# A change to a kernel

A Trainium2 kernel in raw Bass. Each change is traced through the code before it is run; then its result is given, and at the end why.

## The inputs

From the reference program:

~~~python
D_MODEL = 1024
BATCH = 1
SEQ = 256
DEPTH = 2
GRID_W = 64
CTX_LEN = 256
NORM_EPS = 1e-6
N_MOD = 6
HEAD_DIM = 64
N_Q_HEADS = 8
N_KV_HEADS = 2
GROUP = N_Q_HEADS // N_KV_HEADS
ATTN_W = N_Q_HEADS * HEAD_DIM
KV_W = N_KV_HEADS * HEAD_DIM
Q_BLOCK = 128
ROPE_THETA = 10000.0
HYENA_W = D_MODEL // 4
HYENA_SHORT = 3
HYENA_BANDS = 16
HYENA_EMB = 1 + 2 * HYENA_BANDS
HYENA_FFN = 64
HYENA_FAST_DECAY = 0.3
HYENA_SLOW_DECAY = 1.5
HYENA_TARGET = 1e-2
CONF_W = D_MODEL // 4
CONF_K = 31
N_BRANCH = 3
K_OFF = ATTN_W
HY_OFF = K_OFF + 2 * KV_W
CF_OFF = HY_OFF + 3 * HYENA_W
G_OFF = CF_OFF + 2 * CONF_W
IN_W = G_OFF + N_BRANCH * D_MODEL
N_EXPERTS = 16
N_GROUPS = 4
TOPK_GROUPS = 1
TOP_K = 2
EXPERT_FF = D_MODEL // 2
kernel_name = "hybrid_gated_attn_hyena_conformer_moe"
F32 = jnp.float32
~~~

The reference program's inputs, by name, type and shape:

~~~text
x: float32 [1, 256, 1024]
c: float32 [1, 1024]
ctx: float32 [1, 256, 1024]
c_ctx: float32 [1024]
w_mod: float32 [2, 1024, 6144]
b_mod: float32 [2, 6144]
g_norm1: float32 [2, 1024]
g_norm2: float32 [2, 1024]
w_in: float32 [2, 1024, 5120]
q_norm: float32 [2, 64]
k_norm: float32 [2, 64]
hy_short_w: float32 [2, 3, 768]
hy_short_b: float32 [2, 768]
hy_w1: float32 [2, 33, 64]
hy_b1: float32 [2, 64]
hy_w2: float32 [2, 64, 64]
hy_b2: float32 [2, 64]
hy_w3: float32 [2, 64, 512]
hy_freq: float32 [2, 64]
hy_bias: float32 [2, 256]
cf_dw_w: float32 [2, 31, 256]
cf_dw_b: float32 [2, 256]
cf_ln_g: float32 [2, 256]
cf_ln_b: float32 [2, 256]
p_attn: float32 [2, 512, 1024]
p_hyena: float32 [2, 256, 1024]
p_conv: float32 [2, 256, 1024]
w_out: float32 [2, 1024, 1024]
w_router: float32 [1024, 16]
b_router: float32 [16]
w_exp_gate: float32 [2, 16, 1024, 512]
w_exp_up: float32 [2, 16, 1024, 512]
w_exp_down: float32 [2, 16, 512, 1024]
~~~

## The kernel

This version passes the check below. Parts that the changes do not touch are left out, as marked.

~~~python
import math
from contextlib import ExitStack
import numpy as np
import concourse.bass as bass
from concourse import mybir
def shape_constants(seq, hyena_w):
    f = np.float32
    half, quarter = 32, 16
    t = np.arange(seq)
    inv = 10000.0 ** (-np.arange(0, half, 2) / half)
    row, col = (t // 64)[:, None] * inv, (t % 64)[:, None] * inv
    ang = np.concatenate([row, row, col, col], axis=-1).T
# ... lines 13 to 42 left out
def hybrid_backbone(nc, A, out):
    f32, f32r, i32 = mybir.dt.float32, mybir.dt.float32r, mybir.dt.int32
    ALU, ACT, AX = mybir.AluOpType, mybir.ActivationFunctionType, mybir.AxisListType
    MUL, ADD, SUB = ALU.mult, ALU.add, ALU.subtract
    P = 128
    SEQ, D = A["x"].shape[1], A["x"].shape[2]
    DEPTH, NE, FF = A["w_mod"].shape[0], A["w_exp_gate"].shape[1], A["w_exp_gate"].shape[3]
    KT = D // P
    TOK = 2 * SEQ
# ... lines 52 to 58 left out
    PI = 3.1415925
    LAYER_SEMS = (
# ... lines 61 to 72 stand in the diff
        "zr", "vec_in", "fil_in", "fil2_in", "spill",
    )
    units = [("mod", j) for j in range(16)]
    for j in range(8):
        units += [("in", j), ("mod", 16 + j)]
    FIRST_GATE = len(units)
    units += [("gate", 4 + j) for j in range(4)] + [("proj_h", 0)]
    units += [("gate", j) for j in range(4)] + [("proj_a", 0), ("proj_a", 1)]
    units += [("gate", 8 + j) for j in range(4)] + [("proj_c", 0)]
    units += [("out", j) for j in range(4)]
    NU = len(units)
    at = {u: n for n, u in enumerate(units)}
    n_tiles = {"mod": 1, "in": 2, "gate": 2, "proj_h": 8, "proj_a": 4, "proj_c": 8, "out": 2}
    first_tile, total = [], 0
    for kind, _ in units:
        first_tile.append(total)
        total += n_tiles[kind]
    def unit_source(l, n):
        kind, j = units[n]
        if kind == "mod":
            return A["w_mod"][l, :, j * UW:(j + 1) * UW].rearrange("(k p) n -> p k n", p=P)
        if kind in ("in", "gate"):
# ... lines 95 to 98 left out
        if kind == "proj_c":
            return A["p_conv"][l].rearrange("(k p) n -> p k n", p=P)
        if kind == "proj_a":
            return A["p_attn"][l, :, j * 512:(j + 1) * 512].rearrange("(k p) n -> p k n", p=P)
        return A["w_out"][l, :, j * UW:(j + 1) * UW].rearrange("(k p) n -> p k n", p=P)
    def unit_view(buf, n):
        k = {"proj_h": 2, "proj_c": 2, "proj_a": 4}.get(units[n][0], KT)
        return buf[:, :].rearrange("p (k n) -> p k n", k=k)
# ... lines 107 to 113 stand in the diff
        base = [-(-nc.sbuf_base // 64) * 64]
        LIMIT = nc.sbuf_usable_end
        def at_byte(name, shape, dt, off):
            size = 4 * int(np.prod(shape[1:]))
            assert off + size <= LIMIT, (name, off + size - LIMIT)
            return nc.alloc_sbuf_tensor_at(name, shape, dt, offset=off)
# ... lines 120 to 132 left out
        headmean, before = keep("headmean", [P, P]), keep("before", [P, P])
# ... lines 134 to 142 left out
        rsq = keep("rsq", [P, 4, NH])
# ... lines 144 to 148 left out
        R1, R2, R3, R4 = region(16), region(16), region(16), region(16)
        R5, R6, R7, R8 = region(8), region(8), region(8), region(8)
        R9, RK, RV = region(12), region(4), region(2)
        K = 1024
        xT = at_byte("xT", [P, KT, TOK], f32, R7)
        h_hi, h_lo = at_byte("h_hi", [P, KT, TOK], f32r, R1), at_byte("h_lo", [P, KT, TOK], f32r, R2)
# ... lines 155 to 163 left out
        rs = at_byte("rs", [P, TOK], f32, R5 + 6 * K)
        hn = at_byte("hn", [P, 2, TOK], f32, R6)
        hm = at_byte("hm", [P, 2, TOK], f32, R6 + 4 * K)
        feat = at_byte("feat", [33, SEQ], f32, CONV)
        fw1, fw2 = at_byte("fw1", [33, 64], f32, CONV + K), at_byte("fw2", [64, 64], f32, CONV + K + 256)
        fh = at_byte("fh", [64, 2, SEQ], f32, CONV + 2 * K)
        fw3 = at_byte("fw3", [64, 512], f32, RV)
        hfil = at_byte("hfil", [P, 2, 512], f32, R9 + 4 * K)
        habs = at_byte("habs", [P, 2, 512], f32, R9 + 8 * K)
        hrow_d = at_byte("hrow_d", [1, SEQ], f32, R3)
        decay = at_byte("decay", [P, 2, 512], f32, R4)
        fwd0 = at_byte("fwd0", [P, 2, 2, SEQ], f32, R4 + 4 * K)
        hinv = at_byte("hinv", [P, 512], f32, R4 + 8 * K)
        hs = at_byte("hs", [P, 2, SEQ], f32, R4 + 10 * K)
        hd = at_byte("hd", [P, 2, SEQ], f32, R4 + 12 * K)
        H = at_byte("H", [P, 2, 2, SEQ], f32, R9)
        zraw = at_byte("zraw", [P, 4, TOK], f32, R3)
        zsq = at_byte("zsq", [P, 4, TOK], f32, R3 + 8 * K)
# ... lines 182 to 185 left out
        krs = at_byte("krs", [P, TOK], f32, R6 + 6 * K)
# ... lines 187 to 196 left out
        oh_hi, oh_lo = at_byte("oh_hi", [P, 2, TOK], f32r, R7), at_byte("oh_lo", [P, 2, TOK], f32r, R7 + 4 * K)
        gsig = at_byte("gsig", [P, 2, TOK], f32, R3 + 12 * K)
        probs = at_byte("probs", [P, 3, 512], f32, R9)
        pT = at_byte("pT", [P, 3, 512], f32, R9 + 6 * K)
        oa_hi, oa_lo = at_byte("oa_hi", [P, 4, TOK], f32r, R5), at_byte("oa_lo", [P, 4, TOK], f32r, R6)
        csq = at_byte("csq", [P, 2, TOK], f32, R9)
        crs = at_byte("crs", [P, TOK], f32, R9 + 4 * K)
# ... lines 204 to 207 left out
        wr = at_byte("wr", [P, KT, NE], f32, R9)
# ... lines 209 to 221 left out
        pick = at_byte("pick", [P, 4, P], f32r, R4 + 8 * K)
# ... lines 223 to 239 left out
        x_spill = nc.dram_tensor("x_spill", (P, KT * TOK), f32, kind="Internal").ap()
# ... lines 241 to 244 left out
        def sem(l, name):
            if name in LAYER_SEMS:
                return sems[name]
            if (l, name) not in sems:
                sems[l, name] = ctx.enter_context(nc.semaphore(f"{name}_{l}"))
            return sems[l, name]
        class Program:
            def __init__(self, eng, name):
                self.eng, self.steps, self.count = eng, sem("all", name), 0
# ... lines 254 to 267 left out
        def _(sp):
            def load(l, name, dst, src):
                sp.dma_start(dst, src).then_inc(sem(l, name), 16)
            for name, t in (("c_ident", ident), ("c_ones", ones), ("c_headmean", headmean), ("c_before", before),
                            ("c_iota", iota), ("c_rot", rot), ("c_headsum", headsum), ("c_fold", fold),
                            ("c_first", first), ("c_cos", cosT), ("c_sin", sinT)):
                load("all", "const_in", t[:, :], A[name])
            for l in range(DEPTH):
                def unit(n):
                    if n >= RING:
                        sp.wait_ge(sem(l, "hi"), n - RING + 1)
                        sp.wait_ge(sem(l, "lo"), n - RING + 1)
                    sp.dma_start(unit_view(stage[n % RING], n), unit_source(l, n)).then_inc(sem(l, f"w{n % RING}"), 16)
                T = span(l)
# ... lines 282 to 288 stand in the diff
                        if l == 0:
                            sp.wait_ge(sem("all", "xt_act"), 4)
                            sp.wait_ge(sem("all", "xt_dve"), 4)
                        load(l, "fil2_in", decay[:, :, :], A["c_decay"])
                        load(l, "fil2_in", fwd0[:, :, :, :], A["c_fwd"])
                        load(l, "spill", x_spill, xT[:, :, :].rearrange("p k n -> p (k n)"))
                    if l == 0 and n == at["in", 1]:
                        sp.wait_ge(sem("all", "zeros"), 1)
                        for b in range(NE + 1, NI + 1):
                            load("all", "y_zeroed", y_rows[b * P:(b + 1) * P, :], zero_rows[:, :])
                    if n == at["in", 3]:
                        sp.wait_ge(sem(l, "spill"), 16)
                        sp.wait_ge(sem(l, "h_lo"), KT)
                        load(l, "tab_in", fwd[:, :, :, :], A["c_fwd"])
                        load(l, "tab_in", inv[:, :, :, :], A["c_inv"])
                sp.wait_ge(sem(l, "lo"), NU)
# ... lines 305 to 311 stand in the diff
                    sp.dma_start(estage(j).rearrange("p (k n) -> p k n", k=nr // P), src).then_inc(S(f"ew{j}"), 16)
                def y_out(i):
                    sp.wait_ge(S("e_yev"), i + 1)
                    sp.dma_start(y_rows[bass.ds(i * P, P), :], yrow[:, :]).then_inc(S("y_out"), 16)
# ... lines 316 to 323 left out
                sp.wait_ge(S("rows"), 2 * (T // P))
                sp.wait_ge(S("items_ok"), 1)
# ... lines 326 to 334 left out
                sp.sem_inc(sem("all", "engine_done"), 1)
                sp.wait_ge(sem("all", "layer_done"), l + 1)
            sp.wait_ge(sem("all", "rows_out"), 2 * 16)
        @block.gpsimd
        def _(pool):
            def load(l, name, dst, src):
                pool.dma_start(dst, src).then_inc(sem(l, name), 16)
            for l in range(DEPTH):
                T = span(l)
# ... lines 344 to 357 stand in the diff
                    if t == 0:
# ... lines 359 to 366 left out
                pool.sem_inc(sem("all", "engine_done"), 1)
        @block.scalar
        def _(act):
            a = Program(act, "act_steps")
            def fn(out_, in_, f, **kw):
                return nc.scalar.activation(out_, in_, f, **kw)
            def load(l, name, dst, src):
                act.dma_start(dst, src).then_inc(sem(l, name), 16)
            for l in range(DEPTH):
# ... lines 376 to 379 left out
                def split(n):
                    act.wait_ge(S(f"w{n % RING}"), 16 * (n // RING + 1))
                    if n >= RING:
                        act.wait_ge(S("zr"), first_tile[n - RING + 1])
                    fn(whi[n % RING][:, :], stage[n % RING][:, :], ACT.Copy).then_inc(S("hi"), 1)
                def tile_ready(m):
                    act.wait_ge(S("zr"), m + 1)
                def z(m):
# ... lines 388 to 394 stand in the diff
                act.wait_ge(sem(l, "vec_zero"), 1)
                rows = [(0, A["b_mod"][l].rearrange("(r p) -> r p", p=P)), (48, A["g_norm1"][l].rearrange("(r p) -> r p", p=P)),
                        (56, A["g_norm2"][l].rearrange("(r p) -> r p", p=P)),
                        (64, A["hy_short_w"][l].rearrange("k (c p) -> (k c) p", p=P)),
                        (82, A["hy_short_b"][l].rearrange("(r p) -> r p", p=P)), (88, A["cf_dw_b"][l].rearrange("(r p) -> r p", p=P)),
                        (90, A["cf_ln_g"][l].rearrange("(r p) -> r p", p=P)), (92, A["cf_ln_b"][l].rearrange("(r p) -> r p", p=P))]
                for r0, src in rows:
                    load(l, "vec_in", vrow1[r0:r0 + src.shape[0], :], src)
# ... lines 403 to 417 left out
                if l == 0:
                    act.wait_ge(sem("all", "c_in"), 32)
                    fn(crow_s[:, :], crow[:, :], ACT.Silu).then_inc(sem("all", "c_silu"), 1)
                    act.wait_ge(sem("all", "cT"), 1)
                    act.wait_ge(sem("all", "cst_zero"), 1)
                    fn(cst[:, :, 0:2], bank[1][:, 0:16].rearrange("p (s k) -> p k s", s=2), ACT.Copy).then_inc(sem("all", "c_hi"), 1)
                    for k in range(0, KT, 2):
                        act.wait_ge(sem("all", "xt"), k + 1)
                        fn(xT[:, k, :], bank[k][:, :], ACT.Copy).then_inc(sem("all", "xt_act"), 1)
                def squares(k0, k1):
                    for k in range(k0, k1):
# ... lines 429 to 432 left out
                        fn(sq[:, k % 2, 0:T], xT[:, k, 0:T], ACT.Square).then_inc(S("n2_sq"), 1)
                split(0)
                split(1)
                for n, (kind, j) in enumerate(units):
# ... lines 437 to 449 left out
                    if n in (0, 1):
                        for k in range(4 * n, 4 * n + 4):
                            if l == 0:
                                act.wait_ge(sem("all", "xt_dve" if k % 2 else "xt_act"), k // 2 + 1)
                            fn(sq1[:, k, :], xT[:, k, :], ACT.Square).then_inc(S("n1_sq"), 1)
# ... lines 455 to 458 left out
                    if 0 <= n - H_SLOT < KT:
                        k = n - H_SLOT
                        act.wait_ge(S("hn"), k + 1)
                        if k >= 2:
                            act.wait_ge(S("h_lo"), k - 1)
                        for s in range(2):
                            c = slice(s * SEQ, (s + 1) * SEQ)
                            fn(hm[:, k % 2, c], hn[:, k % 2, c], ACT.Identity, scale=amp[:, 0, k, s:s + 1],
                               bias=modT[:, 2 * k + s:2 * k + s + 1]).then_inc(S("hm"), 1)
                        act.wait_ge(S("hm"), 2 * (k + 1))
                        fn(h_hi[:, k, :], hm[:, k % 2, :], ACT.Copy).then_inc(S("h_hi"), 1)
                    if kind == "in" and j < 2:
                        for t in range(2):
# ... lines 472 to 475 left out
                            fn(zsq[:, i, 0:T], zraw[:, i, 0:T], ACT.Square).then_inc(S("q_sq"), 1)
# ... lines 477 to 490 stand in the diff
                        act.wait_ge(S(f"zf{m % 2}"), m // 2 + 1)
# ... lines 492 to 500 stand in the diff
                        for t in range(2):
# ... lines 502 to 504 left out
                                act.wait_ge(S("short"), i - 3)
# ... lines 506 to 511 stand in the diff
                    if kind == "in" and j >= 6:
# ... lines 513 to 520 left out
                    if n == at["mod", 23]:
                        for t in range(2):
                            act.wait_ge(S("hy_o"), t + 1)
                            fn(oh_hi[:, t, 0:T], hyo[:, t, 0:T], ACT.Copy).then_inc(S("oh_hi"), 1)
                    i = n - HEAD0
                    if 1 <= i <= NH:
                        act.wait_ge(S("pT"), NF * (i - 1) + 1)
                        if i >= 2:
                            act.wait_ge(S("pv"), i - 1)
                        fn(pT[:, 0, :], bank[5][:, :], ACT.Copy).then_inc(S("pT_act"), 1)
                    if kind == "gate":
                        for t in range(2):
                            tile_ready(m + t)
                            g = 2 * (j % 4) + t
                            if n < at["gate", 0] and j == 4 and t == 0:
                                act.wait_ge(S("glu_ok"), 2)
                                act.wait_ge(S("oh_lo"), 2)
# ... lines 538 to 542 left out
                    if 1 <= i <= NH and NS == 2:
                        act.wait_ge(S("pT"), NF * i)
                        fn(pT[:, 2, :], bank[5][:, :], ACT.Copy).then_inc(S("pT_act"), 1)
                    if 0 <= i < NH:
                        act.wait_ge(S("nmax"), i + 1)
                        if i >= 1:
                            act.wait_ge(S("pT"), NF * i)
                        for c in range(T // P):
                            src = bank[2 + c][:, :] if c < 2 else bank[4][:, (c - 2) * 256:(c - 1) * 256]
                            dst = probs[:, c, :] if c < 2 else probs[:, 2, (c - 2) * 256:(c - 1) * 256]
                            ins = fn(dst, src, ACT.Exp, bias=small[:, 4 + c:5 + c], scale=rsq[:, c, i:i + 1],
                                     accum_out=small[:, 8 + c:9 + c])
                            ins.then_inc(S("exp"), 1)
                    if 1 <= i <= NH:
                        if i % 2 == 0:
                            act.wait_ge(S("pv"), i)
                            fn(oa_hi[:, i // 2 - 1, 0:T], bank[7][:, 0:T], ACT.Copy).then_inc(S("oa_hi"), 1)
                    if n == at["gate", 8]:
# ... lines 561 to 566 stand in the diff
                            fn(co[:, t, 0:T], conv[:, t, 0:T], ACT.Silu, scale=vec[:, 90 + t:91 + t],
                               bias=vec[:, 92 + t:93 + t]).then_inc(S("cf_o"), 1)
                            act.wait_ge(S("cf_o"), t + 1)
                            fn(oc_hi[:, t, 0:T], co[:, t, 0:T], ACT.Copy).then_inc(S("oc_hi"), 1)
                    if kind == "proj_c":
# ... lines 572 to 575 left out
                act.wait_ge(S("mean_sq"), 5)
                fn(rs[:, 0:T], rs[:, 0:T], ACT.Sqrt).then_inc(S("root"), 1)
                for k in range(KT):
                    act.wait_ge(S("hn"), KT + k + 1)
# ... lines 580 to 591 left out
                act.wait_ge(S("hi"), NU)
                act.wait_ge(S("zr"), total)
                act.sem_inc(S("e_hi"), EW)
                act.sem_inc(S("y_out"), 16)
                def esplit(i, j):
                    act.wait_ge(S(f"ew{j}"), (i + 1) * 16)
                    act.wait_ge(S("e_used"), i * EW + j + 1)
                    fn(half_unit(whi, j % EP), estage(j), ACT.Copy).then_inc(S("e_hi"), 1)
                def gathered(i):
                    act.wait_ge(S("e_used"), i * EW - 4 + EP)
# ... lines 602 to 635 left out
                act.sem_inc(sem("all", "engine_done"), 1)
                if l == DEPTH - 1:
                    for t in range(2):
                        act.wait_ge(sem("all", "orow_ok"), 2 * (t + 1))
                        act.dma_start(out[0, t * P:(t + 1) * P, :], orow[:, t, :]).then_inc(sem("all", "rows_out"), 16)
                    act.wait_ge(sem("all", "rows_out"), 32)
        @block.vector
        def _(dve):
            v = Program(dve, "dve_steps")
            V = nc.vector
            def tt(o, x, y, op):
                return V.tensor_tensor(o, x, y, op)
# ... lines 648 to 651 left out
            V.memset(cst[:, :, :].bitcast(f32), 0.0).then_inc(sem("all", "cst_zero"), 1)
            V.memset(zero_rows[:, :], 0.0).then_inc(sem("all", "zeros"), 1)
            v.then(V.memset(glu[:, :, :, :], 0.0))
            dve.wait_ge(sem("all", "const_in"), 11 * 16)
            for l in range(DEPTH):
# ... lines 657 to 661 left out
                def split(n):
                    dve.wait_ge(S("hi"), n + 1)
                    if n >= RING:
                        dve.wait_ge(S("zr"), first_tile[n - RING + 1])
                    tt(wlo[n % RING][:, :], stage[n % RING][:, :], whi[n % RING][:, :].bitcast(f32), SUB).then_inc(S("lo"), 1)
                def tile_ready(m):
                    dve.wait_ge(S("zr"), m + 1)
# ... lines 669 to 672 left out
                def modulation(half):
                    lo_, hi_ = (0, 32) if half == 0 else (32, 96)
                    dve.wait_ge(S("modcol"), 8 if half == 0 else 24)
                    b = vec[:, lo_ // 2:hi_ // 2].unsqueeze(2).to_broadcast([P, (hi_ - lo_) // 2, 2])
                    v.then(tt(modT[:, lo_:hi_].rearrange("p (c s) -> p c s", s=2), bank[7][:, lo_:hi_].rearrange("p (c s) -> p c s", s=2), b, ADD))
                    sc = (16, 64)[half]
                    g = vec[:, 48 + 8 * half:56 + 8 * half].unsqueeze(2).to_broadcast([P, KT, 2])
                    src = modT[:, sc:sc + 16].rearrange("p (k s) -> p k s", s=2)
                    v.then(ts(amp[:, half, :, :], src, 1.0, None, ADD))
                    v.then(tt(amp[:, half, :, :], amp[:, half, :, :], g, MUL))
# ... lines 683 to 685 left out
                def inverse_rms(name, T_, bnk):
                    dve.wait_ge(S(f"{name}_stat"), KT)
                    ts(rs[:, 0:T_], bnk[:, 0:T_], 1.0 / D, EPS, MUL, ADD).then_inc(S("mean_sq"), 1)
                    dve.wait_ge(S("root"), 1 if name == "n1" else 5)
# ... lines 690 to 696 stand in the diff
                def vectors():
                    dve.wait_ge(S("vecT"), 1)
# ... lines 699 to 701 left out
                if l == 0:
                    dve.wait_ge(sem("all", "c_hi"), 1)
                    tt(cst[:, :, 2:4], bank[1][:, 0:16].rearrange("p (s k) -> p k s", s=2), cst[:, :, 0:2].bitcast(f32), SUB).then_inc(sem("all", "c_lo"), 1)
                    for k in range(1, KT, 2):
                        dve.wait_ge(sem("all", "xt"), k + 1)
                        V.tensor_copy(xT[:, k, :], bank[k][:, :]).then_inc(sem("all", "xt_dve"), 1)
# ... lines 708 to 729 left out
                split(0)
                split(1)
# ... lines 732 to 738 stand in the diff
                    if n in (1, 3):
                        sine_argument(n // 2)
                    if n == 5:
                        dve.wait_ge(S("fil2_in"), 32)
# ... lines 743 to 749 stand in the diff
                            v.then(tt(hfil[:, t, :], hfil[:, t, :], hinv[:, :], MUL))
                        v.then(V.memset(hfil[0:1, 0, SEQ:2 * SEQ], 0.0))
                        v.step(tt(hs[:, :, :], hfil[:, :, 0:SEQ], hfil[:, :, SEQ:2 * SEQ], ADD))
# ... lines 753 to 774 stand in the diff
                            dve.wait_ge(S(f"zf{(m + t) % 2}"), (m + t) // 2 + 1)
                            if i == 0:
                                dve.wait_ge(S("h_lo"), KT)
                            ts(q[:, i, 0:T], zraw[:, i, 0:T], vcol(94), None, MUL).then_inc(S("q_g"), 1)
                    if n == Q_SLOT:
                        dve.wait_ge(S("q_stat"), 1)
# ... lines 781 to 786 stand in the diff
                            dve.wait_ge(S("q_rot"), 4)
                            dve.wait_ge(S("q_g"), i + 1)
                            v.then(tt(ropet[:, i % 2, :], bank[2 + i // 2][:, (i % 2) * SEQ:(i % 2 + 1) * SEQ], sinT[:, :], MUL))
                            v.then(tt(q[:, i, 0:SEQ], q[:, i, 0:SEQ], cosT[:, :], MUL))
                            tt(q[:, i, 0:SEQ], q[:, i, 0:SEQ], ropet[:, i % 2, :], ADD).then_inc(S("q_ok"), 1)
# ... lines 792 to 802 stand in the diff
                        v.then(tt(kraw[:, 0:SEQ], kraw[:, 0:SEQ], ropet[:, 0, :], ADD))
                        if l == 0:
                            dve.wait_ge(sem("all", "y_zeroed"), (NI - NE) * 16)
# ... lines 806 to 846 left out
                    if n == at["mod", 23]:
                        for t in range(2):
                            dve.wait_ge(S("y_hy"), t + 1)
                            tt(hyo[:, t, 0:T], bank[5 + t][:, 0:T], zhy[:, t, 0:T], MUL).then_inc(S("hy_o"), 1)
                            dve.wait_ge(S("oh_hi"), t + 1)
                            tt(oh_lo[:, t, 0:T], hyo[:, t, 0:T], oh_hi[:, t, 0:T].bitcast(f32), SUB).then_inc(S("oh_lo"), 1)
                        modulation(1)
                        dve.sem_inc(S("mod_done"), 1)
                    if kind in ("proj_h", "proj_a", "proj_c"):
                        mg = first_tile[at["gate", {"proj_h": 7, "proj_a": 3, "proj_c": 11}[kind]]]
                        for t in range(2):
                            dve.wait_ge(S(f"zf{(mg + t) % 2}"), (mg + t) // 2 + 1)
                        for t in range(n_tiles[kind]):
# ... lines 860 to 863 left out
                            if kind == "proj_h":
                                tt(merged[:, g, 0:T], gates[:, g, 0:T], zt, MUL).then_inc(free, 1)
                                dve.wait_ge(free, (m + t) // 2 + 1)
                                dve.sem_inc(S("mg_h"), 1)
                            else:
# ... lines 869 to 874 stand in the diff
                        if i >= 2:
                            dve.wait_ge(S("pv"), i - 1)
                        V.tensor_copy(pT[:, 1, :], bank[6][:, :]).then_inc(S("pT_dve"), 1)
                    if 0 <= i < NH:
# ... lines 879 to 884 left out
                        stt(small[:, 4:4 + NT], small[:, 0:NT], -1.0, rsq[:, 0:NT, i], MUL, MUL).then_inc(S("nmax"), 1)
                        dve.wait_ge(S("exp"), NT * (i + 1))
                        v.then(V.reciprocal(small[:, 12:12 + NT], small[:, 8:8 + NT]))
                        for c in range(NT):
                            p_ = probs[:, c, :] if c < 2 else probs[:, 2, (c - 2) * 256:(c - 1) * 256]
                            ts(p_, p_, small[:, 12 + c:13 + c], None, MUL).then_inc(S("probs"), 1)
# ... lines 891 to 897 stand in the diff
                        if taps_done == 31:
                            dve.sem_inc(S("conv_ok"), 1)
                    if n == at["gate", 8]:
# ... lines 901 to 903 left out
                    if n == at["gate", 9]:
                        dve.wait_ge(S("cf_var"), 1)
                        ts(crs[:, 0:T], bank[6][:, 0:T], 1.0 / 256, EPS, MUL, ADD).then_inc(S("mean_sq"), 1)
                        dve.wait_ge(S("root"), 4)
                        v.then(V.reciprocal(crs[:, 0:T], crs[:, 0:T]))
                        for t in range(2):
                            tt(conv[:, t, 0:T], conv[:, t, 0:T], crs[:, 0:T], MUL).then_inc(S("cf_n"), 1)
                    if n == at["gate", 10]:
                        for t in range(2):
# ... lines 913 to 919 stand in the diff
                            for s in range(NS):
                                c = slice(s * SEQ, (s + 1) * SEQ)
                                ins = stt(xT[:, k, c], z(m + t)[:, c], shift(2, k, s), xT[:, k, c], MUL, ADD)
# ... lines 923 to 926 left out
                for k in range(KT):
                    if k >= 2:
                        dve.wait_ge(S("h2"), NS * (k - 1))
                    tt(hn[:, k % 2, 0:T], xT[:, k, 0:T], rs[:, 0:T], MUL).then_inc(S("hn"), 1)
                W = NT * NE
                dve.wait_ge(sem("all", "b_in"), 16)
# ... lines 933 to 999 left out
                ts(items_i[0:1, NI:NI + 1], end[0:1, NE - 1:NE], -1.0, None, ADD).then_inc(S("items_ok"), 1)
# ... lines 1001 to 1015 left out
                dve.wait_ge(S("lo"), NU)
                dve.wait_ge(S("zr"), total)
                dve.sem_inc(S("e_lo"), EW)
                def esplit(i, j):
                    dve.wait_ge(S("e_hi"), i * EW + j + 1 + EW)
                    dve.wait_ge(S("e_used"), i * EW + j + 1)
                    tt(half_unit(wlo, j % EP), estage(j), half_unit(whi, j % EP).bitcast(f32), SUB).then_inc(S("e_lo"), 1)
                def picks(i, col):
# ... lines 1024 to 1031 stand in the diff
                    dve.wait_ge(S("e_used"), i * EW - 4 + EP)
                    V.tensor_copy(xg_lo[:, 4 * c:4 * c + 4, :].rearrange("p k n -> p (k n)"), bank[4 + c][:, :]).then_inc(S("xg_lo"), 1)
                def item(i, more):
# ... lines 1035 to 1039 left out
                    dve.wait_ge(S("e_used"), i * EW + 8 + EP)
# ... lines 1041 to 1044 left out
                    tt(a_lo[:, :, :].rearrange("p k n -> p (k n)"), bank[0][:, :], a_hi[:, :, :].rearrange("p k n -> p (k n)").bitcast(f32), SUB).then_inc(S("a_lo"), 1)
# ... lines 1046 to 1053 left out
                dve.wait_ge(S("items_ok"), 1)
# ... lines 1055 to 1063 left out
                dve.sem_inc(S("rows_ok"), 1)
                for t in range(NT):
# ... lines 1066 to 1073 left out
                    for k in range(KT):
# ... lines 1075 to 1077 left out
                        stt(xT[:, k, c_], bank[b][:, (k % 4) * P:(k % 4 + 1) * P], shift(5, k, s), xT[:, k, c_], MUL, ADD).then_inc(S("x_moe"), 1)
                dve.wait_ge(S("x_moe"), NT * KT)
                dve.sem_inc(S("moe_x"), 1)
                if l < DEPTH - 1:
                    dve.wait_ge(sem("all", "engine_done"), 4 * (l + 1))
                    dve.sem_clear(range(numbers[0], numbers[-1] + 1)).then_inc(sem("all", "layer_done"), 1)
                else:
                    for t in range(2):
                        for c in range(2):
                            dve.wait_ge(sem("all", "oT"), 2 * t + c + 1)
                            V.tensor_copy(orow[:, t, c * 512:(c + 1) * 512], bank[2 * t + c][:, :]).then_inc(sem("all", "orow_ok"), 1)
                    dve.sem_inc(sem("all", "layer_done"), 1)
        @block.tensor
        def _(pe):
# ... lines 1092 to 1094 left out
            pe.wait_ge(sem("all", "const_in"), 11 * 16)
            for l in range(DEPTH):
                T = span(l)
                NS = seqs(l)
                NF = 3 if NS == 2 else 2
                NT = T // P
# ... lines 1101 to 1107 stand in the diff
                    T_(bank[6][:, NVEC1:NVEC1 + NVEC2], vrow2[0:NVEC2, :], NVEC2).then_inc(S("vecT"), 1)
                if l == 0:
                    vectors()
                    pe.wait_ge(sem("all", "c_silu"), 1)
                    T_(bank[1][:, 0:16], crow_s[:, :], 16).then_inc(sem("all", "cT"), 1)
                    pe.wait_ge(sem("all", "x_in"), 32)
# ... lines 1114 to 1117 left out
                            pe.wait_ge(sem("all", "c_lo"), 1)
                        for t in range(4):
                            ins = T_(bank[k][:, t * P:(t + 1) * P], xrow[:, t, k * P:(k + 1) * P])
                        ins.then_inc(sem("all", "xt"), 1)
                    pe.wait_ge(sem("all", "xt_act"), 4)
                    pe.wait_ge(sem("all", "xt_dve"), 4)
# ... lines 1124 to 1132 left out
                def mod_columns(jj):
                    mm = first_tile[at["mod", jj]]
                    pe.wait_ge(S(f"zf{mm % 2}"), mm // 2 + 1)
                    if jj == 8:
                        pe.wait_ge(S("mod_done"), 1)
# ... lines 1138 to 1146 left out
                for n, (kind, j) in enumerate(units):
# ... lines 1148 to 1153 left out
                            pe.wait_ge(sem("all", "c_lo"), 1)
# ... lines 1155 to 1174 left out
                    if kind in ("proj_h", "proj_a", "proj_c"):
# ... lines 1176 to 1178 left out
                        for t in range(n_tiles[kind]):
# ... lines 1180 to 1183 left out
                            ins.then_inc(S("zr"), 1)
# ... lines 1185 to 1210 left out
                    if n == 6:
                        pe.wait_ge(S("f_abs"), 2)
# ... lines 1213 to 1219 stand in the diff
                            for t in range(2):
                                MM(o, fwd0[:, 0, t, f * P:(f + 1) * P], hs[:, t, :], start=(t == 0), stop=False)
                            MM(o, ones[0:1, :], hrow_d[:, :], start=False, stop=True)
# ... lines 1223 to 1227 left out
                    if n == Q_SLOT:
                        pe.wait_ge(S("q_sq"), 4)
                        for i in range(4):
                            for t in range(NT):
                                c = t * NH + 2 * i
                                ins = MM(bank[6][:, c:c + 2], zsq[:, i, t * P:(t + 1) * P], headsum[:, :], start=True, stop=True)
                        ins.then_inc(S("q_stat"), 1)
                        for i in range(4):
                            pe.wait_ge(S("q_g"), i + 1)
                            MM(bank[2 + i // 2][:, (i % 2) * SEQ:(i % 2 + 1) * SEQ], rot[:, :], q[:, i, 0:SEQ], start=True, stop=True).then_inc(S("q_rot"), 1)
                    if n == K_SLOT:
                        pe.wait_ge(S("k_sq"), 1)
                        pe.wait_ge(S("H_ok"), 1)
                        MM(bank[4][:, :], headmean[:, :], ksq[:, :], start=True, stop=True).then_inc(S("k_stat"), 1)
                        mv = first_tile[at["in", 2]] + 1
# ... lines 1243 to 1249 left out
                    if n == U_SLOT:
                        pe.wait_ge(S("v_ok"), 1)
                        pe.wait_ge(S("q_ok"), 4)
# ... lines 1253 to 1305 left out
                    if 1 <= i <= NH:
                        if NS == 2:
                            pe.wait_ge(S("pT_act"), NS * (i - 1) + 1)
# ... lines 1309 to 1311 left out
                            ins.then_inc(S("pT"), 1)
                        h = i - 1
                        if h % 2 == 0:
                            if h == 0:
                                pe.wait_ge(S("mod_done"), 2)
# ... lines 1317 to 1320 left out
                        pe.wait_ge(S("pT_act"), NS * (i - 1) + 1)
                        pe.wait_ge(S("pT_dve"), i)
                        for kt in range(4):
                            ins = MM(o[:, 0:SEQ], vv(kt), pT[:, kt // 2, (kt % 2) * 256:(kt % 2 + 1) * 256], start=(kt == 0), stop=(kt == 3))
                        if NS == 2:
                            pe.wait_ge(S("pT_act"), NS * i)
                            for kt in range(2):
                                ins = MM(o[:, SEQ:TOK], vv(2 + kt), pT[:, 2, kt * 256:(kt + 1) * 256], start=(kt == 0), stop=(kt == 1))
                        ins.then_inc(S("pv"), 1)
                    if n == at["gate", 8]:
# ... lines 1331 to 1334 left out
                    if n == at["gate", 9]:
                        pe.wait_ge(S("cf_sq"), 2)
                        for t in range(2):
# ... lines 1338 to 1344 stand in the diff
                        ins = MM(bank[0][:, t * NE:(t + 1) * NE], h2T[:, k, t * P:(t + 1) * P], wr[:, k, :], start=(k == 0), stop=(k == KT - 1))
# ... lines 1346 to 1352 left out
                pe.wait_ge(S("routed"), 1)
# ... lines 1354 to 1361 left out
                ins.then_inc(S("places"), 1)
                pe.wait_ge(S("row_lo"), 2 * NT)
                pe.sem_inc(S("e_used"), EP)
                pe.sem_inc(S("g_lo"), 2)
                pe.wait_ge(S("items_ok"), 1)
                last = pe.value_load(items_i[0:1, NI:NI + 1], min_val=NE - 1, max_val=NI - 1)
                def gather(i, q0, q1):
                    for q_ in range(q0, q1):
# ... lines 1370 to 1372 left out
                        if q_ == 0:
                            pe.wait_ge(S("pick"), i + 1)
# ... lines 1375 to 1427 left out
                pe.sem_inc(sem("all", "engine_done"), 1)
# ... lines 1429 to 1434 left out
                            ins.then_inc(sem("all", "oT"), 1)
# ... lines 1436 to 1457 left out
~~~

## The check

Each version is built for the chip and then run in the instruction-level simulator with its race detector on. The run must end, and the outputs must be finite and agree with the reference within bounds. A version can fail by a data race, a semaphore race, a deadlock, NaN or inf, wrong values, a read of memory that it has not written, or a refusal by the build. The simulator fills memory that was never written with NaN and refuses most reads of bytes that still belong to an earlier tile. The race detector takes semaphore waits and drains, with what follows from them, as order. Queue order serves between TensorE's matmuls and transposes, except in the row-tile case below; on another engine it does not order a compute instruction's write after an earlier compute instruction's read, whatever the distance. It also counts as data races, when nothing orders them, two engines on one PSUM bank and 32-partition quadrant, reads included; two matmuls from different row tiles of one tiling mode into one bank and quadrant; and two Pool instructions in which different Q7 cores both read or both write the same 16 partitions, the cores being counted from each operand's start partition. A wait on an engine's compute instruction covers its earlier compute instructions. Most reads of SBUF or PSUM bytes last written under another tensor's name are refused, padding included.

## Change 1, to the kernel above

~~~diff
--- before.py
+++ after.py
@@ -61,12 +61,12 @@
         "hn", "mean_sq", "root",
         "H_ok", "U", "Y", "aT", "a_hi", "a_lo", "act_a", "affin", "cf_mean", "cf_n", "cf_o",
         "cf_sq", "cf_var", "cf_xc", "comb0", "combT", "combined", "conv_ok", "e_hi", "e_lo",
-        "e_used", "e_yev", "down_free", "ew0", "ew1", "ew2", "ew3", "ew4", "ew5", "ew6", "ew7", "ew8", "ew9", "ew10", "ew11",
+        "e_used", "e_yev", "ew0", "ew1", "ew2", "ew3", "ew4", "ew5", "ew6", "ew7", "ew8", "ew9", "ew10", "ew11",
         "exp", "f_abs", "f_arg", "f_mm", "f_raw", "f_sd", "f_sin",
         "g_hi", "g_lo", "glu_free", "glu_ok", "h2", "h_hi", "h_lo", "hi",
         "hm", "hy_o", "k_g", "k_ok", "k_rot", "k_sq", "k_stat", "lo", "logits", "m_hi",
         "m_lo", "mg_a", "mg_c", "mg_h", "mod_done", "modcol", "moe_x", "n1_sq", "n1_stat", "n2_sq", "n2_stat", "nmax", "oa_hi", "oa_lo", "oc_hi", "oc_lo",
-        "oh_hi", "oh_lo", "pT", "pT_act", "pT_dve", "pick", "pick_t", "places", "probs", "pv", "q_g", "q_ok", "q_rot", "q_sq", "q_stat", "items_ok", "routed",
+        "oh_hi", "oh_lo", "pT", "pT_act", "pT_dve", "pick", "places", "probs", "pv", "q_g", "q_ok", "q_rot", "q_sq", "q_stat", "items_ok", "routed",
         "row_hi", "row_lo", "rows", "rows_ok", "score", "short", "silu", "tab_in", "u", "uT",
         "u_act", "u_dve", "v_ok", "vecT", "vec_ok", "vec_zero", "vrows", "w0", "w1", "w2",
         "x_moe", "xg_hi", "xg_lo", "y_hy", "y_out", "zf0", "zf1",
@@ -107,7 +107,7 @@
     HEAD0 = FIRST_GATE - 1
     NH = 8
     H_SLOT = at["mod", 8]
-    Q_SLOT, K_SLOT, KROT_SLOT = at["mod", 17], at["mod", 18], at["in", 3]
+    Q_SLOT, K_SLOT, KROT_SLOT = at["mod", 17], at["mod", 18], at["mod", 19]
     U_SLOT, Y_SLOT = at["mod", 21], at["in", 7]
     ctx = ExitStack()
     with ctx:
@@ -282,7 +282,7 @@
                 S = lambda name, l=l: sem(l, name)
                 if l > 0:
                     sp.wait_ge(sem("all", "layer_done"), l)
-                    sp.sem_inc(sem("all", "layer_begun"), 1)
+                    sp.sem_inc(sem("all", "passed"), 1)
                 for n in range(NU):
                     unit(n)
                     if n == RING - 1:
@@ -305,7 +305,7 @@
                 def expert_unit(e, i, j):
                     sp.wait_ge(S("e_lo"), i * EW + j + 1)
                     if j == 8:
-                        sp.sem_inc(S("down_free"), 1)
+                        sp.sem_inc(sem("all", "passed"), 1)
                     w, r0, nr = ((A["w_exp_gate"], j % 4, 2 * P) if j < 4 else (A["w_exp_up"], j % 4, 2 * P) if j < 8
                                  else (A["w_exp_down"], j % 4, P))
                     src = w[l, bass.ds(e, 1), r0 * nr:(r0 + 1) * nr, :].rearrange("a (k p) n -> p (a k) n", p=P)
@@ -344,14 +344,17 @@
                 S = lambda name, l=l: sem(l, name)
                 if l > 0:
                     pool.wait_ge(sem("all", "layer_done"), l)
-                    pool.sem_inc(sem("all", "layer_begun"), 1)
+                    pool.sem_inc(sem("all", "passed"), 1)
+                HALF = KT * TOK // 2
+                pool.wait_ge(S("zr"), first_tile[at["gate", 0]])
+                pool.wait_ge(S("spill"), 16)
+                load(l, "x_back", xT[:, 0:KT // 2, :], x_spill[:, 0:HALF])
                 for t in range(KT):
                     pool.wait_ge(S("m_hi"), t + 1)
                     nc.gpsimd.tensor_tensor(m_lo[:, t, 0:T], merged[:, t, 0:T], m_hi[:, t, 0:T].bitcast(f32), SUB).then_inc(S("m_lo"), 1)
                 pool.wait_ge(S("zr"), first_tile[at["out", 0]])
-                pool.wait_ge(S("spill"), 16)
-                load(l, "x_back", xT[:, :, :], x_spill)
-                load(l, "x_back", wr[:, :, :], A["w_router"].rearrange("(k p) n -> p k n", p=P))
+                load(l, "x_back2", xT[:, KT // 2:, :], x_spill[:, HALF:])
+                load(l, "x_back2", wr[:, :, :], A["w_router"].rearrange("(k p) n -> p k n", p=P))
                 if l == 0:
                     pool.wait_ge(sem("all", "y_zeroed"), (NI - NE) * 16)
                 for t in range(T // P):
@@ -388,7 +391,7 @@
                     return bank[m % 2]
                 if l > 0:
                     act.wait_ge(sem("all", "layer_done"), l)
-                    act.sem_inc(sem("all", "layer_begun"), 1)
+                    act.sem_inc(sem("all", "passed"), 1)
                 if l == 0:
                     load("all", "x_in", xrow[:, 0:2, :], A["x"][0].rearrange("(t p) n -> p t n", p=P))
                     load("all", "x_in", xrow[:, 2:4, :], A["ctx"][0].rearrange("(t p) n -> p t n", p=P))
@@ -477,14 +480,6 @@
                     if n == 4:
                         act.wait_ge(S("mean_sq"), 1)
                         fn(rs[:, :], rs[:, :], ACT.Sqrt).then_inc(S("root"), 1)
-                    if n == Q_SLOT:
-                        act.wait_ge(S("mean_sq"), 2)
-                        NQ = (T // P) * NH
-                        fl = rsq[:, :, :].rearrange("p t h -> p (t h)")
-                        fn(fl[:, 0:NQ], fl[:, 0:NQ], ACT.Sqrt).then_inc(S("root"), 1)
-                    if n == at["gate", 9]:
-                        act.wait_ge(S("mean_sq"), 4)
-                        fn(crs[:, 0:T], crs[:, 0:T], ACT.Sqrt).then_inc(S("root"), 1)
                     if kind == "in" and j == 2:
                         tile_ready(m)
                         fn(kraw[:, :], z(m)[:, :], ACT.Copy).then_inc(S(f"zf{m % 2}"), 1)
@@ -492,9 +487,12 @@
                         fn(ksq[:, :], kraw[:, :], ACT.Square).then_inc(S("k_sq"), 1)
                         tile_ready(m + 1)
                         fn(vT[:, :], z(m + 1)[:, :], ACT.Copy).then_inc(S(f"zf{(m + 1) % 2}"), 1)
+                    if n == Q_SLOT + 1:
+                        act.wait_ge(S("mean_sq"), 2)
+                        NQ = (T // P) * NH
+                        fl = rsq[:, :, :].rearrange("p t h -> p (t h)")
+                        fn(fl[:, 0:NQ], fl[:, 0:NQ], ACT.Sqrt).then_inc(S("root"), 1)
                     if n == K_SLOT:
-                        act.wait_ge(S("mean_sq"), 3)
-                        fn(krs[:, :], krs[:, :], ACT.Sqrt).then_inc(S("root"), 1)
                         act.wait_ge(S("vrows"), 1)
                         fn(vr[:, :, :].rearrange("p t n -> p (t n)"), bank[5][:, :], ACT.Copy).then_inc(S("v_ok"), 1)
                     if kind == "in" and 3 <= j < 6:
@@ -506,6 +504,9 @@
                             if i < 4:
                                 act.wait_ge(S("q_ok"), 4)
                             fn(zraw[:, i % 4, 0:T], z(m + t)[:, 0:T], ACT.Copy).then_inc(S(f"zf{(m + t) % 2}"), 1)
+                    if n == K_SLOT + 1:
+                        act.wait_ge(S("mean_sq"), 3)
+                        fn(krs[:, :], krs[:, :], ACT.Sqrt).then_inc(S("root"), 1)
                     if n == U_SLOT:
                         act.wait_ge(S("uT"), 1)
                         fn(urow[:, 0, 0:T], bank[5][:, 0:T], ACT.Copy).then_inc(S("u_act"), 1)
@@ -561,6 +562,9 @@
                         for t in range(2):
                             act.wait_ge(S("cf_xc"), t + 1)
                             fn(csq[:, t, 0:T], conv[:, t, 0:T], ACT.Square).then_inc(S("cf_sq"), 1)
+                    if n == at["gate", 9]:
+                        act.wait_ge(S("mean_sq"), 4)
+                        fn(crs[:, 0:T], crs[:, 0:T], ACT.Sqrt).then_inc(S("root"), 1)
                     if n == at["gate", 10]:
                         for t in range(2):
                             act.wait_ge(S("cf_n"), t + 1)
@@ -690,7 +694,7 @@
                     v.then(V.reciprocal(rs[:, 0:T_], rs[:, 0:T_]))
                 if l > 0:
                     dve.wait_ge(sem("all", "layer_done"), l)
-                    dve.sem_inc(sem("all", "layer_begun"), 1)
+                    dve.sem_inc(sem("all", "passed"), 1)
                 dve.sem_inc(S("glu_free"), 1)
                 v.then(V.memset(vrow1[:, :], 0.0))
                 V.memset(vrow2[:, :], 0.0).then_inc(S("vec_zero"), 1)
@@ -732,7 +736,15 @@
                 taps_done = 0
                 for n, (kind, j) in enumerate(units):
                     m = first_tile[n]
-                    if n + 2 < NU:
+                    if n == H_SLOT:
+                        modulation(0)
+                        dve.sem_inc(S("mod_done"), 1)
+                    if 0 <= n - H_SLOT < KT:
+                        k = n - H_SLOT
+                        if k >= 2:
+                            dve.wait_ge(S("hm"), 2 * (k - 1))
+                        tt(hn[:, k % 2, :], xT[:, k, :], rs[:, :], MUL).then_inc(S("hn"), 1)
+                    if n + 2 < NU and kind not in ("proj_h", "proj_a", "proj_c"):
                         split(n + 2)
                     if n == 0 and l > 0:
                         vectors()
@@ -743,7 +755,7 @@
                         for t in range(2):
                             dve.wait_ge(S("f_mm"), 3 + t)
                             tt(hfil[:, t, :], bank[4 + t][:, :], decay[:, t, :], MUL).then_inc(S("f_raw"), 1)
-                    if n == 7:
+                    if n == at["in", 0]:
                         dve.wait_ge(S("f_mm"), 5)
                         v.then(V.reciprocal(hinv[:, :], bank[6][:, :]))
                         for t in range(2):
@@ -753,22 +765,14 @@
                         tt(hd[:, :, :], hfil[:, :, 0:SEQ], hfil[:, :, SEQ:2 * SEQ], SUB).then_inc(S("f_sd"), 1)
                     if n == 4:
                         inverse_rms("n1", TOK, bank[2])
-                    if n == 8:
+                    if n == at["mod", 17]:
                         dve.wait_ge(S("f_mm"), 6)
                         v.step(V.tensor_copy(H[:, 0, :, :].rearrange("p f n -> p (f n)"), bank[3][:, :]))
                         V.tensor_copy(H[:, 1, :, :].rearrange("p f n -> p (f n)"), bank[4][:, :]).then_inc(S("H_ok"), 1)
-                    if n == H_SLOT:
-                        modulation(0)
-                        dve.sem_inc(S("mod_done"), 1)
-                    if 0 <= n - H_SLOT <= KT:
+                    if 1 <= n - H_SLOT <= KT:
                         k = n - H_SLOT
-                        if k < KT:
-                            if k >= 2:
-                                dve.wait_ge(S("hm"), 2 * (k - 1))
-                            tt(hn[:, k % 2, :], xT[:, k, :], rs[:, :], MUL).then_inc(S("hn"), 1)
-                        if k >= 1:
-                            dve.wait_ge(S("h_hi"), k)
-                            tt(h_lo[:, k - 1, :], hm[:, (k - 1) % 2, :], h_hi[:, k - 1, :].bitcast(f32), SUB).then_inc(S("h_lo"), 1)
+                        dve.wait_ge(S("h_hi"), k)
+                        tt(h_lo[:, k - 1, :], hm[:, (k - 1) % 2, :], h_hi[:, k - 1, :].bitcast(f32), SUB).then_inc(S("h_lo"), 1)
                     if kind == "in" and j < 2:
                         for t in range(2):
                             i = 2 * j + t
@@ -781,6 +785,7 @@
                         NQ = NT * NH
                         fl = rsq[:, :, :].rearrange("p t h -> p (t h)")
                         ts(fl[:, 0:NQ], bank[6][:, 0:NQ], 1.0, 64.0 * EPS, MUL, ADD).then_inc(S("mean_sq"), 1)
+                    if n == Q_SLOT + 1:
                         dve.wait_ge(S("root"), 2)
                         v.then(V.reciprocal(fl[:, 0:NQ], fl[:, 0:NQ]))
                         for i in range(4):
@@ -792,11 +797,12 @@
                     if n == K_SLOT:
                         dve.wait_ge(S("k_stat"), 1)
                         ts(krs[:, :], bank[4][:, :], EPS, None, ADD).then_inc(S("mean_sq"), 1)
+                    if n == K_SLOT + 1:
                         dve.wait_ge(S("root"), 3)
                         v.then(V.reciprocal(krs[:, :], krs[:, :]))
                         v.then(tt(kraw[:, :], kraw[:, :], krs[:, :], MUL))
                         ts(kraw[:, :], kraw[:, :], vcol(95), None, MUL).then_inc(S("k_g"), 1)
-                    if n == KROT_SLOT:
+                    if n == KROT_SLOT + 1:
                         dve.wait_ge(S("k_rot"), 1)
                         v.then(tt(ropet[:, 0, :], bank[4][:, 0:SEQ], sinT[:, :], MUL))
                         v.then(tt(kraw[:, 0:SEQ], kraw[:, 0:SEQ], cosT[:, :], MUL))
@@ -869,6 +875,8 @@
                                 tt(gates[:, g, 0:T], gates[:, g, 0:T], zt, MUL).then_inc(free, 1)
                                 dve.wait_ge(free, (m + t) // 2 + 1)
                                 tt(merged[:, g, 0:T], merged[:, g, 0:T], gates[:, g, 0:T], ADD).then_inc(S("mg_a" if kind == "proj_a" else "mg_c"), 1)
+                    if kind in ("proj_h", "proj_a", "proj_c"):
+                        split(n + 2)
                     i = n - HEAD0
                     if 1 <= i <= NH:
                         dve.wait_ge(S("pT"), NF * (i - 1) + 2)
@@ -891,7 +899,7 @@
                     if 1 <= i <= NH and i % 2 == 0:
                         dve.wait_ge(S("oa_hi"), i // 2)
                         tt(oa_lo[:, i // 2 - 1, 0:T], bank[7][:, 0:T], oa_hi[:, i // 2 - 1, 0:T].bitcast(f32), SUB).then_inc(S("oa_lo"), 1)
-                    if at["in", 7] <= n < at["gate", 8] and taps_done < 31:
+                    if at["in", 7] <= n < at["gate", 8] and n + 1 != at["proj_h", 0] and taps_done < 31:
                         more = 2 if n < FIRST_GATE else 4
                         taps(taps_done, taps_done + more)
                         taps_done = min(31, taps_done + more)
@@ -913,7 +921,7 @@
                             dve.wait_ge(S("oc_hi"), t + 1)
                             tt(oc_lo[:, t, 0:T], co[:, t, 0:T], oc_hi[:, t, 0:T].bitcast(f32), SUB).then_inc(S("oc_lo"), 1)
                     if kind == "out":
-                        dve.wait_ge(S("x_back"), 32)
+                        dve.wait_ge(S("x_back" if j < 2 else "x_back2"), 16 if j < 2 else 32)
                         for t in range(2):
                             k = 2 * j + t
                             tile_ready(m + t)
@@ -1024,8 +1032,6 @@
                     dve.wait_ge(S("g_lo"), i * 2 + 2)
                     for t in range(NT):
                         ins = ts(pick[:, t, :], iota[:, :], posm[:, t, col], None, ALU.is_equal)
-                        if t < NT - 1:
-                            ins.then_inc(S("pick_t"), 1)
                     ins.then_inc(S("pick"), 1)
                 def gathered(i, c):
                     dve.wait_ge(S("g_lo"), i * 2 + c + 3)
@@ -1101,7 +1107,7 @@
                 S = lambda name, l=l: sem(l, name)
                 if l > 0:
                     pe.wait_ge(sem("all", "layer_done"), l)
-                    pe.sem_inc(sem("all", "layer_begun"), 1)
+                    pe.sem_inc(sem("all", "passed"), 1)
                 def vectors():
                     pe.wait_ge(S("vec_in"), 16 * 16)
                     T_(bank[6][:, 0:NVEC1], vrow1[0:NVEC1, :], NVEC1)
@@ -1213,7 +1219,7 @@
                         for t in range(2):
                             ins = MM(bank[6][:, :], ones[:, :], habs[:, t, :], start=(t == 0), stop=(t == 1))
                         ins.then_inc(S("f_mm"), 1)
-                    if n == 7:
+                    if n == at["in", 1]:
                         pe.wait_ge(S("f_sd"), 1)
                         for f in range(2):
                             o = bank[3][:, f * SEQ:(f + 1) * SEQ]
@@ -1338,7 +1344,7 @@
                             ins = MM(bank[6][:, 0:T], ones[:, :], csq[:, t, 0:T], start=(t == 0), stop=(t == 1))
                         ins.then_inc(S("cf_var"), 1)
                 square_sums(KT - 2, KT)
-                pe.wait_ge(S("x_back"), 32)
+                pe.wait_ge(S("x_back2"), 32)
                 pe.wait_ge(S("h2"), NS * KT)
                 for t in range(NT):
                     for k in range(KT):
~~~

### Trace

1. The diff, in its order.
 - Semaphore list: drops `down_free` and `pick_t`.
 - `KROT_SLOT` moves from `in 3` to `mod 19`.
 - SP, Pool, ACT, DVE and PE: `layer_begun` and `down_free` increments become `passed`.
 - Pool: the `xT` reload is split in halves over `x_back` and `x_back2`; the first half is issued at `first_tile[at["gate", 0]]`; `wr` counts on `x_back2`.
 - ACT: three Sqrts (`rsq`, `krs`, `crs`) move later in the unit or to the next unit.
 - DVE: `modulation(0)` and `hn` go before `split(n + 2)`; `split` goes last in `proj_*` units.
 - DVE: filter normalisation (`hinv`, `hfil`, `hs`, `hd`) moves from unit 7 to `in 0`; the copy of banks 3 and 4 to `H` moves from unit 8 to `mod 17`.
 - DVE: the finishes of q, k and k-rotation move one slot later; one `taps` slot is skipped; the `xT` waits are split; `pick_t` is gone.
 - PE: the filter transform (`fwd0`, `hs`, `hrow_d`, bank 3, and `f_mm`) moves from unit 7 to `in 1`; the router wait is on `x_back2`.

2. Unit numbers. `mod 0..15` are 0..15, then the pairs give `in 0`=16, `mod 16`=17, `in 1`=18, `mod 17`=19, `in 2`=20, `mod 18`=21, `in 3`=22, `mod 19`=23, up to `mod 23`=31. Then come `gate 4..7`=32..35, `proj_h`=36, `gate 0..3`=37..40, `proj_a`=41,42, `gate 8..11`=43..46, `proj_c`=47, `out`=48..51. Tiles: unit 16 has 16 and 17, unit 17 has 18, unit 18 has 19 and 20, unit 19 has 21. So `H_SLOT`=8, `Q_SLOT`=19, `K_SLOT`=21, `KROT_SLOT`=23.

3. Semaphores. Does any printed wait use `passed`, `down_free` or `pick_t`? None does. `passed` stays outside the cleared range because `sem("all", ...)` with a name not in the list makes its own semaphore. Removing `pick_t` leaves the last `ins.then_inc(S("pick"), 1)`, and a wait on it covers the earlier writes of DVE. Two list names go and `x_back2` adds one per layer, two in all, so the number does not grow. Closed.

4. First half of the reload. `xT` is 8 x 512 x 4 = 16 KiB from R7; `xT[:, 0:4]` is the 8 KiB of R7. `oh_hi` and `oh_lo` fill R7 to R7 + 8 K and are read by `proj_h`. The wait `zr >= first_tile[at["gate", 0]]` covers every `proj_h` tile, since PE's matmuls complete in order. DVE's read of `oh_hi` precedes its `oh_lo` increment. Tenants of R7 named in left-out lines cannot be judged. DVE waits 16 on one DMA for k = 0..3 and 32 on two for k = 4..7: full counts, each on its own semaphore. The Trainium skill says only the full count means that the data landed, which these satisfy. The source halves, columns 0..2047 and 2048..4095, match k 0..3 and 4..7.

5. Moved `modulation(0)`. At unit 8 DVE waits `modcol` 8 before `split(10)`. DVE has already split units 8 and 9, so PE can run both without `split(10)`. The exact unit of `mod_columns(7)` is in left-out lines. `hn` at k = 0 reads `rs`, finished at unit 4. No failure shows.

6. Root moves. `mean_sq` 2 is written by DVE at unit 19 and Sqrt follows on ACT at unit 20; DVE waits `root` 2 at unit 20. `mean_sq` 3 is at unit 21 and `root` 3 at unit 22. `k_g` then comes at DVE unit 22 and k rotation is read by DVE at unit 24; PE's rotation is at 23. The order of root counts stays 2, 3, 4. `fl` and `NQ` persist in the DVE function from unit 19 to 20. Closed.

7. Filter transform, placement. PE now does this at unit 18:
 `MM(o, fwd0[:, 0, t, ...], hs[:, t, :], ...)` and `MM(o, ones[0:1, :], hrow_d[:, :], start=False, stop=True)`.
 It waits `f_sd`, incremented by DVE at unit 16 before DVE's own `zf` waits there, so no cycle appears. Are the operands still intact at unit 18? `hs` is R4 + 10 K and `fwd0` R4 + 4 K; no printed tensor written between units 7 and 18 lies there. `hrow_d` is `[1, SEQ]` at R3: bytes R3 to R3 + 1 K of partition 0.

8. Who else uses R3? `zraw = at_byte("zraw", [P, 4, TOK], f32, R3)`. Slice `zraw[:, 0, :]` covers R3 to R3 + 2 K on all partitions, the whole of `hrow_d` included. In `kind == "in" and j < 2` ACT fills `zraw[:, i]` from the tile; the writing lines are left out, but the printed `fn(zsq[:, i, 0:T], zraw[:, i, 0:T], ACT.Square)` and DVE's `ts(q[:, i, 0:T], zraw[:, i, 0:T], ...)` after `zf` of tile `m + t`, with `i = 2 * j + t`, show that `zraw[:, 0]` holds tile 16 after unit 16.

9. Is that write before PE's read? Tiles alternate on `bank[m % 2]`. Tile 18 (unit 17) reuses bank 0 and so needs tile 16 drained, which is the `zraw[:, 0]` copy. The unit matmuls of 17 stand before the `in 1` block of PE in program order, so the passing scheme of `zf0`/`zf1` puts ACT's write before the `hrow_d` matmul. Could `hrow_d` be written again after unit 16? The DVE filter block, printed in full, writes only `hinv`, `hfil`, `hs` and `hd`; no printed line writes `hrow_d`. A late reload in a left-out line would be needed. At unit 7 the read preceded tile 16; at unit 18 it follows. The read takes bytes last written under the name `zraw`, and the check refuses it. Were it allowed, 256 activations of q would be added to the filter spectrum.

10. Could ACT be held by a wait on the transform in a left-out line? The transform ends at PE unit 18, and PE needs bank 0 from ACT for tile 18 first, so such a wait would deadlock instead. No printed line has it.

11. Bank 3. DVE copies `bank[3]` to `H` at unit 19 after `f_mm` 6. PE at `Q_SLOT`=19 writes `bank[2 + i // 2]`, that is bank 3 for i = 2 and 3, after only `q_sq` 4 and `q_g` 3 and 4. Those `q_g` increments come from DVE unit 18, before the `H` copy. `H_ok` is waited on only at `K_SLOT`=21. So PE's write and DVE's read of bank 3 are unordered, and the Trainium skill's PSUM page calls that bank and quadrant overlap a `PSUM_COLLISION`. A second fault, one unit later.

12. Remaining places. `split(n + 2)` at the end of `proj_*` units: unit 47 splits 49, and DVE never skips a split. Taps: the bounded `taps_done` counts unit 30 and 31 at 2 each, giving 4, then 4 at units 32..34 gives 16, 35 is skipped, and units 36..39 bring it to 31. `conv_ok` still fires before `gate 8`.

13. Weighing. The `hrow_d` read is fixed by the bank handshake and comes first, at PE unit 18 of layer 0. The bank 3 race is also real but comes at unit 19. Forecast: a refused read of another tensor's data, with a data race as the alternative if the detector reports first.

Verdict before the run: it reads memory that it has not written, or goes out of bounds (chance of passing: 4 in 100).

### Result

The version read memory that it had not written, or went out of bounds.

~~~text
RuntimeError: Attempt to read data for sbuf tensor hrow_d_103 (id: 60) accessed memory that's potentially conflicting with
  - zraw_110 (line 119, 
~~~

## Trying a fix

Step 9 found it: PE reads `hrow_d` at unit 18 after `zraw` took its bytes in unit 16. The message names the pair as `hrow_d_103` (id 60) and `zraw_110` (line 119), then is cut. Step 11's bank 3 overlap is cured too.

~~~diff
--- before.py
+++ after.py
@@ -756,5 +756,5 @@
                             dve.wait_ge(S("f_mm"), 3 + t)
                             tt(hfil[:, t, :], bank[4 + t][:, :], decay[:, t, :], MUL).then_inc(S("f_raw"), 1)
-                    if n == at["in", 0]:
+                    if n == at["mod", 14]:
                         dve.wait_ge(S("f_mm"), 5)
                         v.then(V.reciprocal(hinv[:, :], bank[6][:, :]))
@@ -766,5 +766,5 @@
                     if n == 4:
                         inverse_rms("n1", TOK, bank[2])
-                    if n == at["mod", 17]:
+                    if n == at["in", 0]:
                         dve.wait_ge(S("f_mm"), 6)
                         v.step(V.tensor_copy(H[:, 0, :, :].rearrange("p f n -> p (f n)"), bank[3][:, :]))
@@ -1220,5 +1220,5 @@
                             ins = MM(bank[6][:, :], ones[:, :], habs[:, t, :], start=(t == 0), stop=(t == 1))
                         ins.then_inc(S("f_mm"), 1)
-                    if n == at["in", 1]:
+                    if n == at["mod", 15]:
                         pe.wait_ge(S("f_sd"), 1)
                         for f in range(2):
~~~

DVE now normalises at unit 14, PE transforms at 15 and DVE copies `H` at 16. Tile 16's `zr` follows the `hrow_d` read, so `zraw` is written after it. The `H` copy precedes every `q_g`, which orders PE's bank 3 write. The waits run forward through units 14, 15 and 16 without a cycle. The remaining risk is a left-out tenant of R7 under the early `x_back` load, or of banks 3 to 6; passing is more likely than not. Chance of passing: 66 in 100.

The patched version passed the check.

The run confirms that the patched version passes; it was not run on a chip. The patch cures the fault: `hrow_d` is read in unit 15, before tile 16 fills `zraw`. It gives up part of the delay: normalising moves from unit 7 to 14, not 16, the transform from 7 to 15, not 18, and the `H` copy from 8 to 16, not 19. The bank 3 cure was not tested alone. The claim of no cycle was read from the printed lines only; the run, which ended, bears it out.

## Why change 1 failed

The rule comes from the check: most reads of bytes last written under another tensor's name are refused, and this matmul's read of `hrow_d` is one of them. Before the change the same overlay stood, but PE's read in unit 7 came before `zraw` was filled.

A chip would be harmed: by the code's layout, q projections would enter the filter spectrum as finite wrong numbers. Not run.

The trace in hindsight. Steps 8 and 9 decided it, and they hold: the `zraw` overlay on `hrow_d`, and the unit order 7, 16, 18.

Step 9 rested partly on left-out lines: the `zraw` fill, the PE wait for `zf0` and the loader of `hrow_d`. The result settles that doubt. Step 4's other tenants of R7 and step 5's place of `mod_columns` were also unseen; the patched version keeps both of those changes and passes.

Two places are told loosely. Steps 1 and 12 put `split(n + 2)` last in the `proj_*` units, but in `proj_h` the copy of bank 6 to `pT`, the `probs` work and the `taps` call still follow it. Step 1 has the k rotation finish one slot later; on DVE it moves from unit 22 to unit 24, as step 6 places it. Neither bears on the fault.

Step 11's second fault, PE writing bank 3 while DVE copies it to `H`, was reported by no run. The patched version does not have it: the copy stands in DVE's unit 16 ahead of the `q_g` increments that PE waits for before it writes the bank.

To carry over. When a PE stage moves to a later unit, list every operand's byte range and the tensors overlaid on it, and check which of them is written between the old unit and the new; do the same for the PSUM bank it fills and the copy out of it.
